# A change to a kernel

A Trainium2 kernel in raw Bass. Each change is traced through the code before it is run; then its result is given, and at the end why.

## The inputs

From the reference program:

~~~python
D_MODEL = 1024
BATCH = 1
SEQ = 256
DEPTH = 2
GRID_W = 64
CTX_LEN = 256
HEAD_DIM = 64
ATTN_WIDTH = D_MODEL // 2
N_Q_HEADS = ATTN_WIDTH // HEAD_DIM
N_KV_HEADS = 2
Q_GROUP = N_Q_HEADS // N_KV_HEADS
KV_WIDTH = N_KV_HEADS * HEAD_DIM
ATTN_SCALE = HEAD_DIM ** -0.5
Q_BLOCK = 128
ROPE_THETA = 10000.0
POOL_WINDOWS = (2, 4, 8, 16)
POOL_WIDTH = D_MODEL - ATTN_WIDTH
POOL_GROUP_DIM = POOL_WIDTH // len(POOL_WINDOWS)
IN_A_WIDTH = ATTN_WIDTH + 2 * KV_WIDTH + POOL_WIDTH
OUT_A_WIDTH = ATTN_WIDTH + POOL_WIDTH
CHUNK = 128
GMLP_WIDTH = D_MODEL
GMLP_GROUPS = 8
GMLP_GROUP_DIM = GMLP_WIDTH // GMLP_GROUPS
D_FF = 2816
N_MOD = 9
EPS = 1e-6
N_EVEN = (DEPTH + 1) // 2
N_ODD = DEPTH // 2
CHUNK_2 = 64
ROPE_BASE = 10000.0
RET_HEADS = 4
RET_DIM = 128
RET_VDIM = 128
ATT_HEADS = 8
ATT_DIM = 64
ATT_LEFT_CHUNKS = 8
REL_CLIP = 128
REL_SIZE = CHUNK_2 - 1 + REL_CLIP + 1
SB_HEADS = 16
SB_DIM = 64
SB_BLOCK = 128
N_EXPERTS = 16
N_GROUPS = 4
TOP_K = 2
D_EXPERT = 512
def setup_inputs(seed=0):
    out = dict(first_inputs(seed))
    for name, value in second_inputs(seed + 1).items():
        if name != "x":
            out[name + "_2"] = value
    return out
def setup_inputs(seed=0):
    import zlib
    import numpy as np
    out = dict(_drawn_inputs(seed))
    spreads = {}
    factors = {'qk_norm_g': 5.309,
     'norm1_g_2': 4.371,
     'att_q_norm_g_2': 5.34,
     'att_k_norm_g_2': 7.848,
     'att_rel_bias_2': 3.883}
    for name, (base, spread) in spreads.items():
        noise = np.random.default_rng([zlib.crc32(name.encode()), seed]).standard_normal(out[name].shape)
        drawn = base * np.exp(spread * noise) if base else spread * noise
        out[name] = __import__('jax').numpy.asarray(drawn.astype(out[name].dtype))
    for name, factor in factors.items():
        out[name] = (out[name] * factor).astype(out[name].dtype)
    return out
~~~

## The kernel

This version passes the check below. Parts that the changes do not touch are left out, as marked.

~~~python
from contextlib import ExitStack
import numpy as np
import concourse.bass as bass
from concourse import mybir
ALU = mybir.AluOpType
ACT = mybir.ActivationFunctionType
AX = mybir.AxisListType
F32 = mybir.dt.float32
F32R = mybir.dt.float32r
P = 128
D = 1024
KT = D // P
S = 256
TT = S // P
FF = 2816
FT = FF // P
# ... lines 17 to 21 left out
NE, NG, DE = 16, 4, 512
# ... lines 23 to 25 left out
UW = KT * 2 * P
CAP = 96
SLOTS = 4
# ... lines 29 to 37 left out
UNITS = (
    ("mod", N_FIRST * 4), ("up0", FT), ("down0", KT), ("a_in", 5), ("a_out", 4),
    ("up1", FT), ("down1", KT), ("up2", FT), ("down2", KT), ("c_in", 8), ("c_out", 4),
    ("up3", FT), ("down3", KT), ("e_in", 14), ("e_out", 4), ("moe0", NE * 6),
    ("o_in", 12), ("o_out", 4), ("moe1", NE * 6),
)
UNIT0 = {}
_u = 0
for _name, _n in UNITS:
    UNIT0[_name] = _u
    _u += _n
def ups(f):
    if f == 0:
        return ((4 * N_DUAL, 0, 3, 0, True), (20 - 4 * N_DUAL, 4 * N_DUAL, 3, 3 * N_DUAL, False), (FT - 20, 20, 0, 0, False))
    if f == 3:
        return ((FT, 0, 0, 0, False),)
    return ((20, 0, 1, ROW0[f], False), (FT - 20, 20, 0, 0, False))
# ... lines 55 to 60 left out
LIN0 = {"a_in": 0, "a_out": 5, "c_in": 9, "c_out": 17, "e_in": 21, "e_out": 35, "o_in": 39, "o_out": 51}
HEAD0 = {"a": 0, "e": 3, "r": 7}
ROT0 = {"a": 0, "e": 3}
# ... lines 64 to 69 stand in the diff
COL, _c = {}, 0
for _name, _n in _COLS:
    COL[_name] = slice(_c, _c + _n)
# ... lines 73 to 83 left out
NORMS = ((2 * S, 0, 0, 1, 0, "load"), (2 * S, 0, 3, 4, 1, "down0"), (S, 0, 6, 7, 2, "a_out"),
         (S, 72, 0, 1, 3, "down1"), (S, 72, 3, 4, 4, "down2"), (S, 72, 6, 7, 5, "c_out"),
         (S, 144, 0, 1, 6, "down3"), (S, 144, 3, 4, 8, "e_out"), (S, 192, 0, 1, 7, "moe0"),
         (S, 192, 3, 4, 9, "o_out"))
H_TILE0 = [0]
for _norm in NORMS:
    H_TILE0.append(H_TILE0[-1] + KT * _norm[0] // S)
FFNS = ((0, 0, 2), (2, 0, 8), (3, 72, 2), (5, 72, 8))
MOD_RUNS = ((0, N_FIRST * KT), (N_FIRST * KT, ROW_TILE0))
def tables():
# ... lines 94 to 98 left out
    t["mean128"] = np.full((P, P), 1.0 / P)
    t["mean1024"] = np.full((P, P), 1.0 / D)
# ... lines 101 to 138 left out
    before = np.concatenate([strict, np.ones((P, P)), strict], 1)
    t["before"], t["after"] = before, (before - 1.0) * BIG
    return np.concatenate([np.asarray(t[k], np.float32).reshape(P, n) for k, n in _TABS], 1)
class Line:
    def __init__(self, eng, sem):
        self.eng, self.sem, self.n = eng, sem, 0
    def __call__(self, instruction):
        instruction.then_inc(self.sem, 1)
        self.n += 1
    def wait(self):
        self.eng.wait_ge(self.sem, self.n)
# ... lines 150 to 163 left out
def wait(eng, sem, value):
    if not isinstance(value, int) or value > 0:
        eng.wait_ge(sem, value)
def row(ap, i):
    return ap[:, bass.ds(i, 1), :].rearrange("p a n -> p (a n)")
def program(nc, x_in, cols_in, tabs_in, pool_w_in, w_sp_in, b_sp_in, router_in, router_b_in, rel_in,
            mod_w, mod_dual, mod_rows, up_w, down_w, lin_w, moe_w, ext_dram, out):
    with ExitStack() as ctx:
        def sb(name, shape):
            return ctx.enter_context(nc.sbuf_tensor(name, shape, F32))
        def sem(name):
            return ctx.enter_context(nc.semaphore(name))
        def rounded(name, at, shape):
            return nc.alloc_sbuf_tensor_at(name, shape, F32R, offset=at)
        ring_at = -(-nc.sbuf_base // 32) * 32
# ... lines 179 to 185 stand in the diff
        CAT = sb("CAT", [P, KT, S])
        CB = sb("CB", [P, NE, S])
        cols = sb("cols", [P, NCOLS])
# ... lines 189 to 194 left out
        rel, ext = H[0:8, 1, 0:REL], H[0:8, 0, :]
# ... lines 196 to 208 left out
        full = [sem(f"weights_full{s}") for s in range(SLOTS)]
        unit_done = sem("unit_done")
        ld_first, ld_rest, ld_ext = sem("ld_first"), sem("ld_rest"), sem("ld_ext")
        ext_ready, ext_stored = sem("ext_ready"), sem("ext_stored")
        act_line, dve_line = sem("act_line"), sem("dve_line")
        cond_ready, mods_ready = sem("cond_ready"), sem("mods_ready")
        rows_full = [sem(f"rows_full{k}") for k in range(4)]
        acc_steps, colsum_done, rows_taken = sem("acc_steps"), sem("colsum_done"), sem("rows_taken")
        sq_ready, ms_psum, rt_ready, xn_ready, h_ready = (
            sem(n) for n in ("sq_ready", "ms_psum", "rt_ready", "xn_ready", "h_ready"))
        silu_ready, g_ready, x_updated = sem("silu_ready"), sem("g_ready"), sem("x_updated")
        lin_ready = sem("lin_ready")
        hsq_ready, hms_psum, hrt_ready, hn_ready = (
            sem(n) for n in ("hsq_ready", "hms_psum", "hrt_ready", "hn_ready"))
        rot_psum, rot_ready = sem("rot_psum"), sem("rot_ready")
        pool_psum, pool_ready, poolw_psum = sem("pool_psum"), sem("pool_ready"), sem("poolw_psum")
        at_scores, at_max, at_exp, at_probs, at_tpsum, at_tready, at_out, at_kept = (
            sem(n) for n in ("at_scores", "at_max", "at_exp", "at_probs", "at_tpsum", "at_tready",
                             "at_out", "at_kept"))
        cat_ready = sem("cat_ready")
        v_sums, v_ready, sv_psum = sem("v_sums"), sem("v_ready"), sem("sv_psum")
        re_scores, re_decayed, re_out, re_kept = (
            sem(n) for n in ("re_scores", "re_decayed", "re_out", "re_kept"))
        sb_scores, sb_z, sb_zs, sb_log, sb_l, sb_lm, sb_sums, sb_w, sb_a, sb_out, sb_kept = (
            sem(n) for n in ("sb_scores", "sb_z", "sb_zs", "sb_log", "sb_l", "sb_lm", "sb_sums", "sb_w",
                             "sb_a", "sb_out", "sb_kept"))
        ro_psum, ro_scores, ro_masks, ro_ranks, ro_listed = (
            sem(n) for n in ("ro_psum", "ro_scores", "ro_masks", "ro_ranks", "ro_listed"))
        ht_psum, ht_ready = sem("ht_psum"), sem("ht_ready")
        w_high, w_low = sem("w_high"), sem("w_low")
        mo_sel, mo_gpsum, mo_ghigh, mo_gathered, mo_tpsum, mo_tready, mo_silu, mo_g = (
            sem(n) for n in ("mo_sel", "mo_gpsum", "mo_ghigh", "mo_gathered", "mo_tpsum", "mo_tready",
                             "mo_silu", "mo_g"))
        mo_gtpsum, mo_gthigh, mo_gtready, mo_yhigh, mo_y = (
            sem(n) for n in ("mo_gtpsum", "mo_gthigh", "mo_gtready", "mo_yhigh", "mo_y"))
        y_psum = sem("y_psum")
        rest = [{n: sem(f"rest{l}_{n}") for n in ("full0", "full1", "full2", "full3", "unit", "tpsum", "t",
# ... lines 246 to 251 stand in the diff
        def col(name):
            return cols[:, COL[name]]
        def mod_col(base, m, d, j):
            at = base + m * KT + d
            return M[:, at, j:j + 1]
# ... lines 257 to 262 stand in the diff
            if len(shape) == 1:
                return v
            if len(shape) == 2:
                return v.rearrange("p (a b) -> p a b", a=shape[0])
# ... lines 267 to 281 left out
        HXH, HXL = (rounded(name, G_at + at * 4, [P, KT * CAP]) for name, at in (("HXH", 0), ("HXL", KT * CAP)))
        at = 2 * KT * CAP
        GXH, GXL = (rounded(name, G_at + (at + i * ET * CAP) * 4, [P, ET * CAP]) for i, name in enumerate(("GXH", "GXL")))
        at += 2 * ET * CAP
        YGH, YGL = (rounded(name, G_at + (at + i * D) * 4, [P, D]) for i, name in enumerate(("YGH", "YGL")))
        at += 2 * D
        LIST_T = rounded("LIST_T", G_at + at * 4, [P, 2, S])
        at += 2 * S
        W_HIGH = rounded("W_HIGH", G_at + at * 4, [P, 3, UW])
        assert at + 3 * UW <= FT * 2 * S
# ... lines 292 to 300 left out
        def squares(n, d):
            N, before = NORMS[n][0], NORMS[n][5]
# ... lines 303 to 309 left out
        def _(sp):
            def load(u, g, turns, count, width, src):
                wait(sp, unit_done, count - SLOTS)
                sp.dma_start(ring[:, u % SLOTS, 0:width], src).then_inc(full[u % SLOTS], 16)
            def source(w, i):
                return w[bass.ds(i, 1)].rearrange("a p n -> p (a n)")
            def stream(name, n, w, first, width=UW, peel=0):
                u0 = UNIT0[name]
                repeat(sp, n, SLOTS, lambda g, s, i: load(u0 + s, g, 1, i + (u0 + 1), width,
                                                          source(w, i + first)), peel)
            def up(f):
# ... lines 321 to 339 left out
            def rest_pass(l):
                sems = rest[l]
                u0 = UNIT0[f"moe{l}"]
                sp.wait_ge(ro_listed, l + 1)
                with sp.If(sp.value_load(over[0:1, 0:1], min_val=0, max_val=1) > 0):
                    sp.wait_ge(unit_done, u0 + NE * 6)
                    def body(g, s, i):
                        wait(sp, sems["unit"], i - 3)
                        sp.dma_start(ring[:, s, 0:UW], source(moe_w, i + NE * 6 * l)).then_inc(sems[f"full{s}"], 16)
# ... lines 349 to 371 left out
            sp.wait_ge(x_updated, UPDATES["moe1"])
# ... lines 373 to 375 left out
        def _(pe):
            mm, tr = pe.matmul, pe.transpose
            def arrived(u, g=0, turns=0):
                pe.wait_ge(full[u % SLOTS], g * (16 * turns) + 16 * (u // SLOTS + 1))
            def mod_unit(u, ct):
# ... lines 381 to 385 left out
                last.then_inc(unit_done, 1)
            def first_mods():
                u0 = UNIT0["mod"]
                pe.wait_ge(cond_ready, 1)
                for i in range(N_FIRST * 4):
# ... lines 391 to 393 left out
                    arrived(u0 + i)
                    mod_unit(u0 + i, 2 * i)
# ... lines 396 to 402 left out
            def dual_column_sums(r):
                pe.wait_ge(dual_steps, r * (2 * KT) + 2 * KT)
                for d in range(KT):
                    for j in range(2):
                        last = mm(PS[:, 6, bass.ds(r * (2 * KT) + (2 * (N_FIRST * KT + d) + j), 1)],
                                  DUAL_ACC[:, j, d * P:(d + 1) * P], tab("ones")[:, 0:1], start=True, stop=True)
# ... lines 409 to 414 stand in the diff
                    pe.wait_ge(sq_ready, KT * n + d + 1)
                    last = mm(mean_squares(n), tab("mean1024"), squares(n, d), start=(d == 0), stop=(d == KT - 1))
                last.then_inc(ms_psum, 1)
            def up(f):
                N = NORMS[FFNS[f][0]][0]
                depth = 2 if N > S else 4
                pe.wait_ge(mods_ready, min(f + 1, 2))
                first = UNIT0[f"up{f}"]
# ... lines 423 to 436 stand in the diff
                        if s == 0 and dual and not (isinstance(g, int) and g == 0):
                            dual_column_sums(g - 1)
                        if f == 0 and isinstance(i, int) and i + j0 == 4 * N_DUAL:
# ... lines 440 to 447 left out
            def down(f):
                N = NORMS[FFNS[f][0]][0]
                sides, u0 = N // S, UNIT0[f"down{f}"]
                before = UPDATES[f"down{f}"] - sides * KT
                pe.wait_ge(g_ready, FT * (f + 1))
                def body(g, s, i):
                    arrived(u0 + s, g, 1)
                    wait(pe, x_updated, i * sides + (before - 3 * sides))
                    for j in range(FT):
                        last = mm(PS[:, s, 0:N], ring[:, (u0 + s) % SLOTS, j * P:(j + 1) * P], G[:, j, 0:N],
                                  start=(j == 0), stop=(j == FT - 1))
                    last.then_inc(unit_done, 1)
                repeat(pe, KT, SLOTS, body, peel=(2 if f == 0 else 0))
            def by_features(name, n, unit, tile, after):
                u0, t0 = UNIT0[name] + unit, LIN_TILE0[name] + tile
                def body(g, s, i):
                    arrived(u0 + s, g, 1)
                    wait(pe, lin_ready, i + (t0 - 3))
                    w = slot(u0 + s)
                    for c in range(2):
                        for k in range(KT):
                            if isinstance(i, int) and i == 0 and c == 0:
                                h_arrived(after, k)
                            last = mm(PS[:, (tile + s) % 4, c * S:(c + 1) * S], w[:, k, c * P:(c + 1) * P],
                                      H[:, k, 0:S], start=(k == 0), stop=(k == KT - 1))
                    last.then_inc(unit_done, 1)
                repeat(pe, n, SLOTS, body, peel=1)
            def by_tokens(name, n, unit, tile):
                u0, t0 = UNIT0[name] + unit, LIN_TILE0[name] + tile
                def body(g, s, i):
# ... lines 478 to 484 left out
                    last.then_inc(unit_done, 1)
                repeat(pe, n, SLOTS, body)
            def out_proj(name):
                u0 = UNIT0[name]
                for i in range(4):
# ... lines 490 to 495 left out
                    last.then_inc(unit_done, 1)
# ... lines 497 to 547 left out
            def mixer_a():
                u0 = UNIT0["a_in"]
# ... lines 550 to 558 left out
                last.then_inc(unit_done, 1)
# ... lines 560 to 616 left out
            def mixer_o():
# ... lines 618 to 647 left out
                           start=True, stop=False)
                        mm(PS[rows, 4 + tile % 2, P:S], O_V[:, 1, 64 * h:64 * h + 64], a[:, S:S + P],
                           start=False, stop=True).then_inc(sb_out, 1)
# ... lines 651 to 657 stand in the diff
                        if t == 0:
                            h_arrived(7 + 2 * l, k)
                        last = mm(PS[:, 0, t * NE:(t + 1) * NE], H[:, k, t * P:(t + 1) * P], router_w[:, k, :],
                                  start=(k == 0), stop=(k == KT - 1))
                last.then_inc(ro_psum, 1)
                for c in range(4):
                    t, half = c // 2, c % 2
                    for d in range(4):
                        last = tr(PS[:, 4 + c, d * P:(d + 1) * P], H[:, 4 * half + d, t * P:(t + 1) * P], tab("ident"))
# ... lines 667 to 677 left out
                def gather(e, b):
                    pe.wait_ge(mo_sel, e + (e0 + 1))
                    wait(pe, mo_y, e * 2 + (2 * e0 + b - 3))
# ... lines 681 to 692 left out
                def scatter(e, p):
                    pe.wait_ge(mo_y, e * 2 + (2 * e0 + 2))
                    pe.wait_ge(mo_tready, e + (e0 + 1))
# ... lines 696 to 698 left out
                               LIST_T[0:CAP, p, :], start=False, stop=False, skip_group_check=True)
                def body(g, s, e):
                    more = not (isinstance(e, int) and e == NE - 1)
# ... lines 702 to 708 stand in the diff
                        high, low = W_HIGH[:, f % 3, :], ring_low[:, u % SLOTS, 0:UW]
                        for k in range(KT):
                            for i, (x, w) in enumerate(((HXH, high), (HXH, low), (HXL, high))):
                                last = mm(PS[0:CAP, 2 + f % 2, 0:2 * P], x[:, k * CAP:(k + 1) * CAP],
                                          w[:, k * 2 * P:(k + 1) * 2 * P], start=(k + i == 0), stop=(k + i == KT + 1))
                        last.then_inc(unit_done, 1)
                        if f == 1 and not (isinstance(e, int) and e == 0):
# ... lines 716 to 718 left out
                    pe.wait_ge(mo_g, e * 4 + (4 * e0 + 4))
# ... lines 720 to 723 left out
                    if more:
                        gather(e + 1, 1)
                        turn_list(e + 1)
# ... lines 727 to 733 stand in the diff
                                pe.wait_ge(mo_gathered, e * 2 + (2 * e0 + n + 3))
                            for f in range(2):
                                part = slice((2 * h + f) * CAP, (2 * h + f + 1) * CAP)
                                cut = slice(f * D + n * BANK, f * D + (n + 1) * BANK)
                                for i, (x, w) in enumerate(((GXH, high), (GXH, low), (GXL, high))):
                                    last = mm(PS[0:CAP, n, :], x[:, part], w[:, cut], start=(h + f + i == 0),
                                              stop=(h + f + i == 4), skip_group_check=True)
                        last.then_inc(unit_done, 1)
# ... lines 742 to 751 left out
            def rest_pass(l):
                sems = rest[l]
                with pe.If(pe.value_load(over[0:1, 0:1], min_val=0, max_val=1) > 0):
# ... lines 755 to 768 left out
                    def body(g, s, e):
                        for f in range(ET):
                            u = 6 * s + f
                            pe.wait_ge(sems[f"full{u % SLOTS}"], g * 48 + 16 * (u // SLOTS + 1))
# ... lines 773 to 779 left out
                        for h in range(2):
                            u = 6 * s + 4 + h
                            pe.wait_ge(sems[f"full{u % SLOTS}"], g * 48 + 16 * (u // SLOTS + 1))
# ... lines 783 to 797 left out
            up(1)
            down(1)
            norm(3)
            up(2)
# ... lines 802 to 805 left out
            up(3)
# ... lines 807 to 810 left out
            moe(0)
# ... lines 812 to 814 left out
            moe(1)
        @block.scalar
        def _(act):
            line = Line(act, act_line)
            af = act.activation
# ... lines 820 to 822 left out
            def norm(n):
                N, base, shift, _, _, before = NORMS[n]
                load_table(SQRT)
                for d in range(KT):
                    wait(act, x_updated, UPDATES[before] - (KT - 1 - d) * (N // S) if n else 0)
                    af(squares(n, d), X[:, d, 0:N], ACT.Square).then_inc(sq_ready, 1)
                act.wait_ge(ms_psum, n + 1)
# ... lines 830 to 845 stand in the diff
                        af(SG[:, s % 4, 0:N], src, ACT.Silu).then_inc(silu_ready, 1)
                    repeat(act, n, 4, body, peel=(1 if f == 0 else 0))
            def evacuate(name, tile, unit, dst, src_width=BANK, func=ACT.Copy):
                act.wait_ge(unit_done, UNIT0[name] + unit + 1)
                src = PS[:, tile % 4, :]
                if len(dst.shape) == 3:
                    src = src.rearrange("p (t n) -> p t n", t=dst.shape[1])
                af(dst, src, func).then_inc(lin_ready, 1)
            def head_norm(which, src, sq, r, n):
                for c in range(n):
                    w = slice(c * BANK, (c + 1) * BANK)
                    af(sq[:, w], src[:, w], ACT.Square).then_inc(hsq_ready, 1)
                for c in range(n):
                    act.wait_ge(hms_psum, HEAD0[which] + c + 1)
                    af(r[:, c * BANK:(c + 1) * BANK], PS[:, c, :], ACT.Sqrt, bias=eps[:, 0:1])\
                        .then_inc(hrt_ready, 1)
            def attention(which):
# ... lines 863 to 865 left out
                for s in range(19):
                    if s < 16:
# ... lines 868 to 871 left out
                        af(PROBS[:, s % 4, 0:W], src, ACT.Exp, scale=(0.125 if which == "a" else 1.0),
                           bias=small[:, 4 + s % 4:5 + s % 4], accum_out=small[:, 8 + s % 4:9 + s % 4])\
                            .then_inc(at_exp, 1)
                    if 2 <= s <= 17:
# ... lines 876 to 879 left out
                        af(PT[:, it % 2, 0:W], PS[:, 4 + it % 2, 0:W], ACT.Copy).then_inc(at_tready, 1)
                    if s >= 3 and (s - 3) % 4 == 3:
                        i = (s - 3) // 4
                        act.wait_ge(at_out, first + 4 * i + 4)
                        af(CAT[:, cat0 + i, :], PS[:, 6 + i % 2, 0:S], ACT.Copy).then_inc(at_kept, 1)
            def mixer_a():
# ... lines 886 to 893 left out
                for c in range(2):
                    af(A_POOLED[:, 2 * c:2 * c + 2, :], PS[:, 4 + c, :].rearrange("p (g n) -> p g n", g=2),
                       ACT.Copy).then_inc(pool_ready, 1)
                act.wait_ge(cat_ready, 1)
                attention("a")
            def mixer_c():
# ... lines 900 to 907 left out
                af(small[:, 18:20], small[:, 16:18], ACT.Sqrt, scale=1.0 / D, bias=eps[:, 0:1]).then_inc(v_sums, 1)
            def mixer_e():
# ... lines 910 to 919 left out
                for c in range(2):
                    act.wait_ge(re_out, 2 * c + 2)
                    af(E_T[:, c * BANK:(c + 1) * BANK], PS[:, 4 + c, :], ACT.Copy).then_inc(re_kept, 1)
# ... lines 923 to 926 left out
            def mixer_o():
# ... lines 928 to 932 left out
                for s in range(19):
                    if s < 16:
# ... lines 935 to 942 left out
                        af(e, e, ACT.Ln, bias=1.0).then_inc(sb_log, 1)
                    if 2 <= s <= 17:
# ... lines 945 to 947 left out
                        af(a, a, ACT.Exp).then_inc(sb_a, 1)
                    if s >= 3 and s % 2 == 0:
                        tile = (s - 3) // 2
                        act.wait_ge(sb_out, 2 * tile + 2)
                        af(CAT[:, tile, :], PS[:, 4 + tile % 2, 0:S], ACT.Copy).then_inc(sb_kept, 1)
            def moe(l):
                u0, e0 = UNIT0[f"moe{l}"], NE * l
                act.wait_ge(ro_psum, l + 1)
                af(work[:, 0, :], PS[:, 0, 0:TT * NE], ACT.Sigmoid).then_inc(ro_scores, 1)
# ... lines 957 to 960 left out
                def split(g, s, e, i):
                    u = u0 + 6 * s + i
                    act.wait_ge(full[u % SLOTS], g * 48 + 16 * (u // SLOTS + 1))
                    wait(act, unit_done, e * 6 + (u0 + i - 2))
                    af(W_HIGH[:, i % 3, :], ring[:, u % SLOTS, 0:UW], ACT.Copy).then_inc(w_high, 1)
                def gathered(e, b):
                    act.wait_ge(mo_gpsum, e * 2 + (2 * e0 + b + 1))
                    af(HXH[:, b * 4 * CAP:(b + 1) * 4 * CAP], PS[:, b, 0:4 * CAP], ACT.Copy).then_inc(mo_ghigh, 1)
                def listed(e, p):
                    act.wait_ge(mo_tpsum, e + (e0 + 1))
                    af(LIST_T[0:CAP, p, :], PS[0:CAP, 3, 0:S], ACT.Copy)
                    af(PLACE_W[0:CAP, p:p + 1], PS[0:CAP, 3, S:S + 1], ACT.Copy).then_inc(mo_tready, 1)
                def outputs(e, p):
                    act.wait_ge(mo_tready, e + (e0 + 1))
                    act.wait_ge(unit_done, e * 6 + (u0 + 6))
# ... lines 976 to 978 left out
                def body(g, s, e):
                    if not (isinstance(e, int) and e == 0):
                        outputs(e - 1, 1 - s)
                    for f in range(ET):
                        if f < 3:
                            split(g, s, e, f + 2)
                        act.wait_ge(unit_done, e * 6 + (u0 + f + 1))
                        wait(act, mo_g, e * 4 + (4 * e0 + f - 3))
                        af(GATE[0:CAP, f * P:(f + 1) * P], PS[0:CAP, 2 + f % 2, 0:P], ACT.Silu).then_inc(mo_silu, 1)
# ... lines 988 to 991 left out
                    act.wait_ge(mo_gtpsum, e + (e0 + 1))
                    af(GXH[:, :], PS[:, 2, 0:ET * CAP], ACT.Copy).then_inc(mo_gthigh, 1)
# ... lines 994 to 1006 left out
            def rest_pass(l):
                sems = rest[l]
                with act.If(act.value_load(over[0:1, 0:1], min_val=0, max_val=1) > 0):
                    act.wait_ge(sems["tpsum"], 1)
                    af(combT, PS[0:NE, 1, 0:S], ACT.Copy).then_inc(sems["t"], 1)
                    for c in range(8):
                        act.wait_ge(sems["bpsum"], c + 1)
                        af(CB[:, 2 * c:2 * c + 2, :], PS[:, c % 4, :].rearrange("p (e n) -> p e n", e=2), ACT.Copy)\
                            .then_inc(sems["b"], 1)
                    def body(g, s, e):
                        for f in range(ET):
                            act.wait_ge(sems["unit"], e * 6 + (f + 1))
                            wait(act, sems["weighted"], e * 4 + (f - 3))
                            af(SG[:, f, 0:S], PS[:, f, 0:S], ACT.Silu).then_inc(sems["silu"], 1)
# ... lines 1021 to 1023 left out
            for dst, src in ((tabs[:, :], tabs_in), (rel[:, :], rel_in), (router_w[:, :, :], router_in),
                             (router_b[:, :, :], router_b_in), (pool_w[:, :, :], pool_w_in),
                             (w_sp[:, :, :], w_sp_in), (b_sp[:, :, :], b_sp_in)):
                act.dma_start(dst, src).then_inc(ld_rest, 16)
            act.wait_ge(ld_first, 32)
            af(cond[:, :, :].rearrange("p k c -> p (k c)"), col("c"), ACT.Silu).then_inc(cond_ready, 1)
            c_cols = col("c").rearrange("p (k c) -> p k c", c=4)
            af(cond_rows[:, 0:N_ROWS_C, :], c_cols[:, :, 0].unsqueeze(1).to_broadcast([P, N_ROWS_C, KT]), ACT.Silu)\
                .then_inc(cond_ready, 1)
            af(cond_rows[:, N_ROWS_C:, :], c_cols[:, :, 2].unsqueeze(1).to_broadcast([P, N_ROWS - N_ROWS_C, KT]),
               ACT.Silu).then_inc(cond_ready, 1)
            act.wait_ge(eps_ready, 1)
            norm(0)
# ... lines 1037 to 1048 stand in the diff
            mixer_e()
            norm(7)
            moe(0)
# ... lines 1052 to 1054 left out
            moe(1)
# ... lines 1056 to 1069 left out
                pool.tensor_tensor(zs, z, tab("after"), ALU.add).then_inc(sb_zs, 1)
                pool.wait_ge(sb_l, h + 1)
                pool.tensor_tensor(lm, lm, tab("before"), ALU.mult).then_inc(sb_lm, 1)
        @block.vector
        def _(dve):
            line = Line(dve, dve_line)
            tt, ts, stt = dve.tensor_tensor, dve.tensor_scalar, dve.scalar_tensor_tensor
            cond_flat = cond_rows[:, :, :].rearrange("p r k -> p (r k)")
            def take_mods(run, sem, value):
                a, b = MOD_RUNS[run]
                dve.wait_ge(sem, value)
                bias = cols[:, COL["mod_b"].start + a:COL["mod_b"].start + b]
                src = PS[:, 6, 2 * a:2 * b].rearrange("p (n j) -> p n j", j=2)
                line(tt(M[:, a:b, 0], src[:, :, 0], bias, ALU.add))
                tt(M[:, a:b, 1], src[:, :, 1], bias, ALU.add).then_inc(mods_ready, 1)
                dve.wait_ge(mods_ready, run + 1)
                line.wait()
            def norm_columns(n):
                N, base, _, scale, gain, _ = NORMS[n]
                g = cols[:, COL["norm"].start + gain * KT:COL["norm"].start + (gain + 1) * KT]
                for j in range(N // S):
# ... lines 1091 to 1097 left out
            def norm(n):
                N = NORMS[n][0]
                if n:
                    norm_columns(n)
                dve.wait_ge(rt_ready, n + 1)
                line(dve.reciprocal(rs[:, 0:N], rt[:, 0:N]))
# ... lines 1104 to 1114 stand in the diff
                            take_row(row0 + (s - 2), (4, 5, 7)[s - 2])
                        dve.wait_ge(silu_ready, i + (FT * f + j0 + 1))
                        src = PS[:, 2 * (s % 2) + 1, :] if N > S else PS[:, s % 4, S:2 * S]
                        tt(row(G[:, :, 0:N], i + j0), SG[:, s % 4, 0:N], src, ALU.mult).then_inc(g_ready, 1)
# ... lines 1119 to 1126 left out
                        if f == 0 and isinstance(i, int) and i + j0 == 4 * N_DUAL - 1:
# ... lines 1128 to 1155 left out
            def down(f):
                N = NORMS[FFNS[f][0]][0]
                _, base, gate = FFNS[f]
                u0 = UNIT0[f"down{f}"]
# ... lines 1160 to 1163 left out
                def body(g, s, i):
                    dve.wait_ge(unit_done, i + (u0 + 1))
# ... lines 1166 to 1170 left out
            def add_out(name, base, gate):
                for d in range(KT):
                    if d % 2 == 0:
                        dve.wait_ge(unit_done, UNIT0[name] + d // 2 + 1)
# ... lines 1175 to 1177 left out
            def head_norm(which, src, r, gains):
                for c, gain in enumerate(gains):
# ... lines 1180 to 1183 left out
                    if gain is None:
                        tt(src[:, w], src[:, w], r[:, w], ALU.mult).then_inc(hn_ready, 1)
# ... lines 1186 to 1188 left out
            def rotation(which, src, width, t, r, cos, sin):
                for c in range(0, width, BANK):
# ... lines 1191 to 1197 left out
                    tt(src[:, c:c + n], t[:, c:c + n], r[:, c:c + n], ALU.add).then_inc(rot_ready, 1)
# ... lines 1199 to 1268 left out
            def mixer_o():
                for s in range(18):
# ... lines 1271 to 1276 left out
                    if s >= 2:
# ... lines 1278 to 1281 left out
                        tt(o_work("a", h), o_work("zs", h), PS[:, 2 + h % 2, 0:384], ALU.subtract).then_inc(sb_w, 1)
# ... lines 1283 to 1288 left out
            def route(l):
# ... lines 1290 to 1299 left out
                def first_best(dst, value, best, key, weights, n):
                    step(dve.tensor_reduce(w2(best), by_token(value), AX.X, ALU.max))
                    step(tt(by_token(key), by_token(value), per_token(best, n), ALU.is_equal))
                    step(tt(key, key, weights, ALU.mult))
                    step(dve.tensor_reduce(w2(best), by_token(key), AX.X, ALU.max))
                    step(tt(by_token(dst), by_token(key), per_token(best, n), ALU.is_equal))
                dve.wait_ge(ro_scores, l + 1)
                step(tt(w(1), w(0), router_b[:, :, :].rearrange("p t e -> p (t e)"), ALU.add))
                e = [by_group(w(1))[:, :, i] for i in range(4)]
                line(tt(w8(2), e[0], e[1], ALU.max))
                line(tt(w8(3), e[0], e[1], ALU.min))
                line(tt(w8(4), e[2], e[3], ALU.max))
                step(tt(w8(5), e[2], e[3], ALU.min))
                line(tt(w8(6), w8(2), w8(4), ALU.max))
                line(tt(w8(7), w8(2), w8(4), ALU.min))
                step(tt(w8(8), w8(3), w8(5), ALU.max))
                step(tt(w8(9), w8(7), w8(8), ALU.max))
                step(tt(w8(10), w8(6), w8(9), ALU.add))
                first_best(w8(11), w8(10), 12, w8(13), tab("w4"), 4)
                line(ts(w8(14), w8(11), BIG, -BIG, ALU.mult, ALU.add))
                step(tt(by_group(w(15)), by_group(w(1)), per_group(11), ALU.mult))
                step(tt(by_group(w(15)), by_group(w(15)), per_group(14), ALU.add))
# ... lines 1322 to 1324 left out
                tt(w(16), w(16), w(18), ALU.add).then_inc(ro_masks, 1)
                dve.wait_ge(ro_masks, l + 1)
                step(tt(w(19), w(0), w(16), ALU.mult))
                step(dve.tensor_reduce(w2(20), by_token(w(19)), AX.X, ALU.add))
                step(dve.reciprocal(w2(21), w2(20)))
                line(tt(by_token(w(22)), by_token(w(19)), per_token(21, NE), ALU.mult))
                dve.wait_ge(ro_ranks, l + 1)
                step(stt(out=w(23), in0=PS[:, 1, 0:2 * NE], scalar=1.0, in1=w(16), op0=ALU.add, op1=ALU.mult))
                step(ts(w(23), w(23), -1.0, None, ALU.add))
                step(dve.tensor_reduce(w2(20)[:, 0:1], PS[:, 1, 2 * NE:3 * NE], AX.X, ALU.max))
                line(ts(over[:, :], w2(20)[0:1, 0:1], CAP + 0.5, None, ALU.is_gt))
# ... lines 1336 to 1342 stand in the diff
                    wait(dve, mo_tpsum, e + e0)
                    for t in range(TT):
                        last = ts(LIST[:, t, :], tab("iota"), work[:, 23, bass.ds(e + t * NE, 1)], None, ALU.is_equal)
# ... lines 1346 to 1352 stand in the diff
                    dve.wait_ge(mo_ghigh, e * 2 + (2 * e0 + b + 1))
                    w = slice(b * 4 * CAP, (b + 1) * 4 * CAP)
                    tt(HXL[:, w], PS[:, b, 0:4 * CAP], HXH[:, w], ALU.subtract).then_inc(mo_gathered, 1)
                def outputs(e, p):
                    for n in range(2):
                        dve.wait_ge(mo_yhigh, e * 2 + (2 * e0 + n + 1))
                        w = slice(n * BANK, (n + 1) * BANK)
                        stt(out=YGL[0:CAP, w], in0=PS[0:CAP, n, :], scalar=PLACE_W[0:CAP, p:p + 1], in1=YGH[0:CAP, w],
                            op0=ALU.mult, op1=ALU.subtract).then_inc(mo_y, 1)
                def body(g, s, e):
                    more = not (isinstance(e, int) and e == NE - 1)
                    if not (isinstance(e, int) and e == 0):
                        outputs(e - 1, 1 - s)
                    for f in range(ET):
                        if f < 3:
                            split(s, e, f + 2)
                        dve.wait_ge(mo_silu, e * 4 + (4 * e0 + f + 1))
                        w = slice(f * P, (f + 1) * P)
                        if f == 0:
                            wait(dve, mo_gtpsum, e + e0)
                        tt(GT[0:CAP, w], GATE[0:CAP, w], PS[0:CAP, 2 + f % 2, P:2 * P], ALU.mult).then_inc(mo_g, 1)
                        if f == 1 and more:
                            lists(e + 1)
                    split(s, e, 5)
                    if more:
                        gathered(e + 1, 0)
                    dve.wait_ge(mo_gthigh, e + (e0 + 1))
                    tt(GXL[:, :], PS[:, 2, 0:ET * CAP], GXH[:, :], ALU.subtract).then_inc(mo_gtready, 1)
                    if more:
                        gathered(e + 1, 1)
                        split(s, e, 6)
                        split(s, e, 7)
# ... lines 1385 to 1397 left out
            def rest_pass(l):
                sems = rest[l]
                with dve.If(dve.value_load(over[0:1, 0:1], min_val=0, max_val=1) > 0):
                    def body(g, s, e):
                        for f in range(ET):
                            dve.wait_ge(sems["silu"], e * 4 + (f + 1))
                            tt(SG[:, f, S:2 * S], SG[:, f, 0:S], row(CB, e), ALU.mult).then_inc(sems["weighted"], 1)
                            dve.wait_ge(sems["weighted"], e * 4 + (f + 1))
                            wait(dve, sems["unit"], e * 6 - 6)
                            tt(G[:, 4 * s + f, 0:S], SG[:, f, S:2 * S], PS[:, f, S:2 * S], ALU.mult)\
# ... lines 1408 to 1417 left out
            take_mods(0, unit_done, UNIT0["up0"])
            norm_columns(0)
            up(0)
# ... lines 1421 to 1434 stand in the diff
            norm(6)
            mixer_e()
            norm(7)
            moe(0)
# ... lines 1439 to 1441 left out
            moe(1)
def units_of(w):
    m = w.shape[-1]
    return w.reshape(KT, P, m // 256, 256).transpose(2, 1, 0, 3).reshape(m // 256, P, UW)
def pairs_of(gate, up):
    m = gate.shape[-1]
    both = np.stack([gate, up], 1).reshape(KT, P, 2, m // P, P)
    return both.transpose(3, 1, 0, 2, 4).reshape(m // P, P, UW)
def by_partition(v):
    return v.reshape(-1, P).T
def kernel(**inputs):
# ... lines 1453 to 1479 left out
    up = np.concatenate([pairs_of(w[:, :FF], w[:, FF:]) for w in w13])
    w2 = a["ffn_w2"].reshape(4, FT, P, KT, P)
    down = w2.transpose(0, 3, 2, 1, 4).reshape(4 * KT, P, FT * P)
    moe = np.empty((2, NE, 6, P, UW), np.float32)
# ... lines 1484 to 1504 left out
~~~

## The check

Each version is built for the chip and then run in the instruction-level simulator with its race detector on. The run must end, and the outputs must be finite and agree with the reference within bounds. A version can fail by a data race, a semaphore race, a deadlock, NaN or inf, wrong values, a read of memory that it has not written, or a refusal by the build. The simulator fills memory that was never written with NaN and refuses most reads of bytes that still belong to an earlier tile.

## Change 1, to the kernel above

~~~diff
--- before.py
+++ after.py
@@ -64,6 +64,8 @@
 LIN_TILE0 = {"a_in": 0, "c_in": 6, "e_in": 14, "o_in": 28}
 UPDATES = {"load": 0, "down0": 16, "a_out": 24, "down1": 32, "down2": 40, "c_out": 48, "down3": 56, "e_out": 64,
            "moe0": 72, "o_out": 80, "moe1": 88}
+SPLIT0 = {"up1": 0, "up2": FT, "up3": 2 * FT, "moe0": 3 * FT, "moe1": 3 * FT + 6 * NE}
+H_SPLIT0 = {2: 0, 3: KT, 5: 2 * KT}
 REST = 16 * 7
 _COLS = (("c", KT * 4), ("mod_b", MOD_TILES), ("norm", 10 * KT), ("pool_scale", 4), ("v_gain", KT),
          ("q_gain", 1), ("k_gain", 1), ("aq_gain", 1), ("ak_gain", 1))
@@ -179,7 +181,10 @@
         ring = sb("ring", [P, SLOTS, FT * P])
         ring_low = rounded("ring_low", ring_at, [P, SLOTS, FT * P])
         X = sb("X", [P, KT, 2 * S])
+        H_at = -(-nc.sbuf_base // 32) * 32
         H = sb("H", [P, KT, 2 * S])
+        h_parts = rounded("h_parts", H_at, [P, KT, 2 * S])
+        H_LOW, H_HIGH = h_parts[:, :, 0:S], h_parts[:, :, S:2 * S]
         G_at = -(-nc.sbuf_base // 32) * 32
         G = sb("G", [P, FT, 2 * S])
         SG = sb("SG", [P, 4, BANK])
@@ -246,6 +251,7 @@
                                                   "bpsum", "b", "silu", "weighted", "g")} for l in range(2)]
         dual_full = [sem(f"dual_full{k}") for k in range(2)]
         dual_steps, dual_summed, scales_ready = sem("dual_steps"), sem("dual_summed"), sem("scales_ready")
+        h_high, h_low = sem("h_high"), sem("h_low")
         stored, eps_ready = sem("stored"), sem("eps_ready")
         def tab(name):
             return tabs[:, TAB[name]]
@@ -257,6 +263,10 @@
         def slot(u, k=KT):
             return ring[:, u % SLOTS, 0:UW].rearrange("p (k c) -> p k c", k=k)
         g_flat = G[:, :, :].rearrange("p a b -> p (a b)")
+        g_parts = rounded("g_parts", G_at, [P, FT, 2 * S])
+        UP_HIGH = [g_parts[:, KT * i:KT * (i + 1), S:2 * S] for i in range(2)]
+        def by_tile(ap):
+            return ap.rearrange("p (k c) -> p k c", k=KT)
         def scratch(at, *shape):
             n = int(np.prod(shape))
             v = g_flat[:, at:at + n]
@@ -409,6 +419,8 @@
                 last.then_inc(dual_summed, 1)
             def h_arrived(n, k):
                 pe.wait_ge(h_ready, H_TILE0[n] + (k + 1) * (NORMS[n][0] // S))
+            def h_split(n, k):
+                pe.wait_ge(h_low, H_SPLIT0[n] + k + 1)
             def norm(n):
                 N = NORMS[n][0]
                 for d in range(KT):
@@ -423,14 +435,23 @@
                 for n, j0, rows, row0, dual in ups(f):
                     def body(g, s, i):
                         u = first + j0 + s
-                        arrived(u, g, 1)
+                        if N > S:
+                            arrived(u, g, 1)
+                        else:
+                            pe.wait_ge(w_low, i + (SPLIT0[f"up{f}"] + j0 + 1))
                         wait(pe, g_ready, i + (FT * f + j0 - depth + 1))
                         w = slot(u)
                         for h in range(2):
                             dst = PS[:, 2 * (s % 2) + h, :] if N > S else PS[:, s % 4, h * S:(h + 1) * S]
                             for k in range(KT):
                                 if isinstance(i, int) and i + j0 == 0 and h == 0:
-                                    h_arrived(FFNS[f][0], k)
+                                    (h_arrived if N > S else h_split)(FFNS[f][0], k)
+                                if N == S:
+                                    high = UP_HIGH[s % 2][:, k, h * P:(h + 1) * P]
+                                    low = by_tile(ring_low[:, u % SLOTS, 0:UW])[:, k, h * P:(h + 1) * P]
+                                    for j, (a, b) in enumerate(((high, H_HIGH), (high, H_LOW), (low, H_HIGH))):
+                                        last = mm(dst, a, b[:, k, :], start=(k + j == 0), stop=(k + j == KT + 1))
+                                    continue
                                 last = mm(dst, w[:, k, h * P:(h + 1) * P], H[:, k, 0:N],
                                           start=(k == 0), stop=(k == KT - 1))
                         last.then_inc(unit_done, 1)
@@ -651,7 +672,7 @@
                 pe.wait_ge(sb_kept, 8)
                 out_proj("o_out")
             def moe(l):
-                u0, e0 = UNIT0[f"moe{l}"], NE * l
+                u0, v0, e0 = UNIT0[f"moe{l}"], SPLIT0[f"moe{l}"], NE * l
                 mask = work[:, 16, :].rearrange("p (t e) -> p t e", t=TT)
                 for t in range(TT):
                     for k in range(KT):
@@ -702,7 +723,7 @@
                     pe.wait_ge(mo_gathered, e * 2 + (2 * e0 + 2))
                     for f in range(ET):
                         u = u0 + 6 * s + f
-                        pe.wait_ge(w_low, e * 6 + (6 * e0 + f + 1))
+                        pe.wait_ge(w_low, e * 6 + (v0 + f + 1))
                         if f == 1:
                             pe.wait_ge(mo_tready, e + (e0 + 1))
                         wait(pe, mo_g, e * 4 + (4 * e0 + f - 1))
@@ -727,7 +748,7 @@
                     pe.wait_ge(mo_gtready, e + (e0 + 1))
                     for h in range(2):
                         u = u0 + 6 * s + 4 + h
-                        pe.wait_ge(w_low, e * 6 + (6 * e0 + h + 5))
+                        pe.wait_ge(w_low, e * 6 + (v0 + h + 5))
                         high, low = W_HIGH[:, (4 + h) % 3, :], ring_low[:, u % SLOTS, 0:UW]
                         for n in range(2):
                             if more and h == 0:
@@ -830,16 +851,30 @@
                 af(rt[:, 0:N], mean_squares(n), ACT.Sqrt, bias=eps[:, 0:1]).then_inc(rt_ready, 1)
                 if n == 0:
                     act.wait_ge(scales_ready, 2)
+                def high(d):
+                    act.wait_ge(h_ready, H_TILE0[n] + d + 1)
+                    af(H_HIGH[:, d, :], H[:, d, 0:S], ACT.Copy).then_inc(h_high, 1)
                 for d in range(KT):
                     act.wait_ge(xn_ready, KT * n + d + 1)
                     for j in range(N // S):
                         h = H[:, d, j * S:(j + 1) * S]
                         af(h, h, ACT.Identity, scale=NA[:, n, j, d:d + 1],
                            bias=mod_col(base, shift, d, j)).then_inc(h_ready, 1)
+                    if n in H_SPLIT0 and d:
+                        high(d - 1)
+                if n in H_SPLIT0:
+                    high(KT - 1)
+            def split(f, g, s, i):
+                u = UNIT0[f"up{f}"] + s
+                act.wait_ge(full[u % SLOTS], g * 16 + 16 * (u // SLOTS + 1))
+                act.wait_ge(unit_done, i + (UNIT0[f"up{f}"] - 1))
+                af(UP_HIGH[s % 2], by_tile(ring[:, u % SLOTS, 0:UW]), ACT.Copy).then_inc(w_high, 1)
             def up(f):
                 N = NORMS[FFNS[f][0]][0]
                 for n, j0, _, _, _ in ups(f):
                     def body(g, s, i):
+                        if f and not (isinstance(i, int) and i + j0 + 1 >= FT):
+                            split(f, g, s + j0 + 1, i + (j0 + 1))
                         act.wait_ge(unit_done, i + (UNIT0[f"up{f}"] + j0 + 1))
                         wait(act, g_ready, i + (FT * f + j0 - 3))
                         src = PS[:, 2 * (s % 2), :] if N > S else PS[:, s % 4, 0:S]
@@ -1037,12 +1072,15 @@
             up(0)
             norm(1)
             mixer_a()
+            split(1, 0, 0, 0)
             norm(2)
             up(1)
+            split(2, 0, 0, 0)
             norm(3)
             up(2)
             norm(4)
             mixer_c()
+            split(3, 0, 0, 0)
             norm(5)
             up(3)
             norm(6)
@@ -1104,11 +1142,21 @@
                 line.wait()
                 for d in range(KT):
                     tt(H[:, d, 0:N], X[:, d, 0:N], rs[:, 0:N], ALU.mult).then_inc(xn_ready, 1)
+                for d in range(KT if n in H_SPLIT0 else 0):
+                    dve.wait_ge(h_high, H_SPLIT0[n] + d + 1)
+                    tt(H_LOW[:, d, :], H[:, d, 0:S], H_HIGH[:, d, :], ALU.subtract).then_inc(h_low, 1)
+            def split(f, s, i):
+                u = UNIT0[f"up{f}"] + s
+                dve.wait_ge(w_high, i + (SPLIT0[f"up{f}"] + 1))
+                tt(by_tile(ring_low[:, u % SLOTS, 0:UW]), by_tile(ring[:, u % SLOTS, 0:UW]), UP_HIGH[s % 2],
+                   ALU.subtract).then_inc(w_low, 1)
             def up(f):
                 N = NORMS[FFNS[f][0]][0]
                 for n, j0, rows, first_row, dual in ups(f):
                     def body(g, s, i):
                         row0 = g * rows + first_row
+                        if f and not (isinstance(i, int) and i + j0 + 1 >= FT):
+                            split(f, s + j0 + 1, i + (j0 + 1))
                         if f == 0 and isinstance(i, int) and i + j0 == 4 * N_DUAL + 1:
                             take_mods(1, dual_summed, N_DUAL)
                         if rows == 3 and s >= 2:
@@ -1336,7 +1384,7 @@
                 step(ts(w(17), w(23), CAP - 0.5, None, ALU.is_gt))
                 tt(w(17), w(17), w(22), ALU.mult).then_inc(ro_listed, 1)
             def moe(l):
-                u0, e0 = UNIT0[f"moe{l}"], NE * l
+                u0, v0, e0 = UNIT0[f"moe{l}"], SPLIT0[f"moe{l}"], NE * l
                 route(l)
                 dve.wait_ge(ro_listed, l + 1)
                 def lists(e):
@@ -1346,7 +1394,7 @@
                     last.then_inc(mo_sel, 1)
                 def split(s, e, i):
                     u = u0 + 6 * s + i
-                    dve.wait_ge(w_high, e * 6 + (6 * e0 + i + 1))
+                    dve.wait_ge(w_high, e * 6 + (v0 + i + 1))
                     tt(ring_low[:, u % SLOTS, 0:UW], ring[:, u % SLOTS, 0:UW], W_HIGH[:, i % 3, :], ALU.subtract)\
                         .then_inc(w_low, 1)
                 def gathered(e, b):
@@ -1421,14 +1469,17 @@
             down(0)
             norm(1)
             mixer_a()
+            split(1, 0, 0)
             norm(2)
             up(1)
             down(1)
+            split(2, 0, 0)
             norm(3)
             up(2)
             down(2)
             norm(4)
             mixer_c()
+            split(3, 0, 0)
             norm(5)
             up(3)
             down(3)
~~~

### Trace

1. Hunks in order.
- `SPLIT0`, `H_SPLIT0`: counter bases 0/22/44/66/162 and 0/8/16.
- `h_parts`: F32R alias of H; `H_LOW` is columns 0:256, `H_HIGH` is 256:512.
- New semaphores `h_high`, `h_low`.
- `g_parts`: F32R alias of G; `UP_HIGH[0]` is rows 0-7 and `UP_HIGH[1]` rows 8-15, columns 256:512. `by_tile` is a view.
- PE: `h_split`; `up` for N == S waits `w_low` and runs three F32R matmuls per k.
- PE `moe`: `w_low` bases become `v0`.
- ACT: `high(d)` in `norm`, `split` in `up`, and a lead split before norms 2, 3, 5.
- DVE: `H_LOW` subtract in `norm`, `split` in `up`, lead splits, and `v0` in `moe`.

2. Aliases. `H_at` is the 32-byte rounded base taken just before `sb("H", ...)`, as `ring_at` and `G_at` are taken. Both views have the shape of their tensor, so no space is added. Each `UP_HIGH` is [128, 8, 256], 2048 elements = `UW`. `by_tile` yields [128, 8, 256] too, so the Copy and subtract shapes agree. `pairs_of` lays a unit out as k, then gate/up, then 128 columns, so `[:, k, h * P:(h + 1) * P]` selects what `w` selected.

3. Is the matmul legal and well grouped? Stationary is 128 columns, moving 256, both operands F32R, output fp32 in PSUM. `start` holds only at k=0, j=0. `stop` needs k+j = 9, true only at k=7, j=2. Gate and up halves share bank s%4, so the second start clears has_written bits over the first half; that group has already stopped and its data stays, as the Trainium skill's PSUM page states. The terms high·H_HIGH + high·H_LOW + low·H_HIGH omit only low·low, so the value is a close fp32 product.

4. Weight counters. The lead gives unit 0. In the 20-unit chunk of up1, i=0..19 splits units 1..20; in the chunk at j0=20, i=0 splits 21 and i=1 is skipped. The total is 22. up2 is the same. up3 runs 22 units in one chunk: i=0..20 gives 1..21 and i=21 must be skipped, which needs i to be a Python int in the remainder. `repeat` is left out; 22 is not a multiple of 4, and the remainder of 2 lies outside full groups of 4. Its use there cannot be read directly. With that, `w_high` and `w_low` reach 22, 44, 66, and moe0 starts at 66, moe1 at 66+96 = 162, matching `v0`.

5. Slot arithmetic. Take up1, i=4g+3: `split(f, g, s + j0 + 1, ...)` has s+1 = 4, and the `full` target is g*16 + 16*((UNIT0+4)//4+1), one more load of that slot, which is unit 4g+4. Parity is 4%2 = 0, and PE reads that unit next trip with s=0, `UP_HIGH[0]`. At j0=20, ACT's s+j0+1 = 21 writes `UP_HIGH[1]`, and PE's local s=1 reads `UP_HIGH[1]`; j0 is even, so parities agree.

6. May ACT overwrite an `UP_HIGH` still being read? For unit t it waits `unit_done >= UNIT0 + t - 1`, so unit t-2, the previous user, has completed. PE had waited for that unit's `w_low`, so DVE's read of the same half had ended too. For t=0 of up2, the count is reached with seven down1 units done; up1 is wholly behind it. `down` concurrently reads `G[:, j, 0:N]` with N=256, columns disjoint from 256:512. The g products also go to columns 0:256. Closed.

7. Mixer scratch in G. The split of up1 unit 0 waits until three of the four a_out units are done. Those matmuls follow mixer_a's PE work in program order and depend on finished CAT tiles. Unit 1's split waits for all four. The same holds for mixer_c and c_out. The scratch addresses and the out_proj body are left out, but scratch producing CAT precedes its projection. Can a later mixer overwrite `UP_HIGH` early? The following mixer comes after down and the norm, past all reads.

8. Ring. ACT reads `ring` after `full`. DVE waits `w_high`, then writes `ring_low` over the same bytes in place, each element at its own address. PE waits `w_low`, whose chain includes the load. SP refills only under `wait(sp, unit_done, count - SLOTS)`, so unit u-4 is complete. No reader is left.

9. H parts. In norm(2), H_TILE0 is 32: `high(0)` waits `h_ready >= 33`, so the Identity has completed before its result is copied. A same-engine read is thereby ordered by semaphore and not by queue order. `high(7)` waits 40. DVE waits `h_high` 1..8 and writes `H_LOW[:, d]` over `H[:, d, 0:S]`, which ACT has finished reading. PE waits `h_low` d+1 before k=d at unit 0, h=0; later units follow the same waits. Norm 3 uses 9..16, norm 5 uses 17..24. Both halves are written before the first PE read.

10. Are old readers of H columns 256:512 finished before `high`? Norm(1) filled 512 columns for mixer_a; norm(2) ACT has waited `x_updated` from a_out, so the projections from H are done. For norm(3), the down1 updates imply up1 finished. Does anything need the plain H after norms 2, 3, 5? Their consumers in `FFNS` are up1, up2, up3, which no longer read plain H. The body of `squares` is left out, so its memory cannot be checked against `UP_HIGH[0]`, which is live from before norms 2, 3 and 5. Row landing buffers are likewise unprinted; up0 streams rows too while it uses all of G and H at N=512, which speaks against their lying there.

11. Deadlock. PE unit t needs `w_low` t, issued by DVE in body t-1 before its g product. That needs ACT's split in body t-1, which waits only for unit t-2. ACT then waits for unit t-1, which PE can run. PE's `g_ready` wait asks for t-3 products with depth 4. At the boundary, ACT's split for up2 waits for seven down1 units; those need DVE's `x_updated`, and DVE runs `down(1)` before `split(2, 0, 0)`, needing no new ACT work. For up1, ACT's lead follows its mixer work and DVE's follows the a_out additions. No cycle.

12. Engine rules. ACT and DVE touch only SBUF in the new instructions; ACT reads F32 and writes F32R, as moe's `W_HIGH` does. DVE inputs start at partition 0. Copy is in every activation set by the Trainium skill's ScalarE page, so no table miss. Two more semaphores leave the printed total below the 256 on the core, of which some are reserved.

13. Weighing. No fault was met. The riskiest new access is ACT's write of `UP_HIGH` into G while PE and DVE work; `act.wait_ge(unit_done, i + (UNIT0[f"up{f}"] - 1))` closes it against the previous user, and the column split closes it against g and down. The residual doubts are `squares` and the `repeat` remainder, both unprinted. The forecast is that the version passes.

Verdict before the run: it passes the check (chance of passing: 82 in 100).

### Result

The version passed the check.

## Why change 1 passed

A near version deadlocked:

~~~text
DeadlockException: Deadlock detected!
simulate(): machine quiescent with 42 timeline(s) still parked — deadlock:
  core 0 I-10261: parked on SemWait { wait: SyncWait { sync_type: semaphore, id: 101, ant_name: Some("weights_full1"), wait_mode: sem_ge_imm, wait_value: Some(320), wait_reg: None }, receive_overhead_ns: 4 }
  core 0 I-12000: parked on SemWait { wait: SyncWait { sync_type: semaphore, id: 118, ant_name: Some("acc_steps"), wait_mode: sem_ge_imm, wait_value: Some(200), wait_reg: None }, receive_overhead_ns: 8 }
[cut]
~~~

From that version to this one:

~~~diff
--- before.py
+++ after.py
@@ -1473,6 +1473,6 @@
             norm(2)
             up(1)
+            down(1)
             split(2, 0, 0)
-            down(1)
             norm(3)
             up(2)
~~~

In this version the Vector queue runs `down(1)` before `split(2, 0, 0)`. This order matters because the up2 lead split sits in a chain.

The vector split waits `w_high`. ACT raises that only after `full` for up2's unit 0 and after `unit_done` reaches `UNIT0["up2"] - 1`, seven down1 units. PE's down1 body i waits for `i - 3` of down1's updates. Without them it completes bodies 0 to 3 and stops at body 4. SP loads up2's unit 0 only when five down1 units are done. With the vector split first, four are done and the updates never come, so the cycle closes.

The near run fits. `weights_full1` at 320 means a slot-1 unit with u//4 = 19, which is unit 77. UNIT0["up2"] is 4·N_FIRST + 69, so this is up2's unit 0 if N_FIRST is 2. N_FIRST is not printed, so ACT's lead split is the likely waiter. SP would need `unit_done` 74 against 73 reached. The `acc_steps` wait is not tied by the printed lines.

The rule comes from the code: an in-order queue must not wait on work that needs its own later instructions. Buffer reuse is held by the split's `unit_done` wait and by the column halves of G.

On a chip. No chip run of this version is shown, and a pass in the simulator leaves that open.

The trace in hindsight. The forecast was right. Step 11 decided it: it named the seven down1 units, their need for `x_updated`, and the vector order that the near version reverses.

Step 11 is false in "which waits only for unit t-2": ACT's `split` also waits `full[u % SLOTS]`. That load needs `unit_done` for the unit four earlier, so it adds no cycle inside up, but at the up2 lead it is likely the wait the message shows.

Steps 4, 7 and 10 rested partly on the left-out `repeat`, mixer scratch and `squares`. The pass shows that none of these makes the simulator fail here.

To carry over. When a lead step for the next stage is added to several engine queues, check on each queue that it stands after the updates which the step's own `unit_done` and load waits need, counting how far PE gets without them.
